# A change to a kernel

A Trainium2 kernel in raw Bass. Each change is traced through the code before it is run; then its result is given, and at the end why.

## The inputs

From the reference program:

~~~python
D_MODEL = 1024
BATCH = 1
SEQ = 256
DEPTH = 1
CHUNK = 64
D_CONV = D_MODEL
CONV_WIDTH = 31
D_SGU = D_MODEL
SGU_BLOCK = 128
SGU_GROUPS = 8
SGU_GROUP_DIM = D_SGU // SGU_GROUPS
D_IN = 2 * D_CONV + 2 * D_SGU + 2 * D_MODEL
SPLITS = (D_CONV, 2 * D_CONV, 2 * D_CONV + 2 * D_SGU, 2 * D_CONV + 2 * D_SGU + D_MODEL)
N_EXPERTS = 32
TOP_K = 4
D_EXPERT = D_MODEL
SWIGLU_LIMIT = 7.0
SWIGLU_ALPHA = 1.702
MOE_BLOCK = 128
LN_EPS = 1e-5
DEEPNORM_ALPHA = float((2 * DEPTH) ** 0.25)
DEEPNORM_BETA = float((8 * DEPTH) ** -0.25)
RET_WIDTH = D_MODEL
RET_HEADS = 8
RET_HEAD_DIM = RET_WIDTH // RET_HEADS
RET_CHUNK = 128
ROPE_BASE = 10000.0
LRU_WIDTH = D_MODEL
LRU_BLOCKS = 8
LRU_BLOCK_DIM = LRU_WIDTH // LRU_BLOCKS
LRU_C = 8.0
CONV_WIDTH_2 = 4
MIX_WIDTH = RET_WIDTH + LRU_WIDTH
IN_SPLITS = (RET_WIDTH, 2 * RET_WIDTH, 3 * RET_WIDTH, 4 * RET_WIDTH, 4 * RET_WIDTH + LRU_WIDTH)
IN_WIDTH = 4 * RET_WIDTH + 2 * LRU_WIDTH
NORM_EPS = 1e-6
DEPTH_3 = 2
N_MIXERS = 2
def setup_inputs(seed=0):
    out = dict(first_inputs(seed))
    for name, value in second_inputs(seed + 1).items():
        if name != "x":
            out[name + "_2"] = value
    for name, value in third_inputs(seed + 2).items():
        if name != "x":
            out[name + "_3"] = value
    return out
def setup_inputs(seed=0):
    import zlib
    import numpy as np
    out = dict(_drawn_inputs(seed))
    spreads = {}
    factors = {'b_in': 6.262,
     'conv_b': 8.0,
     'ln_a_g': 7.749,
     'ln_a_b': 8.0,
     'b_a': 8.0,
     'ln_v_g': 8.0,
     'ln_v_b': 8.0,
     'b_s': 4.489,
     'b_b': 8.0,
     'b_out': 3.607,
     'b_router': 7.708,
     'b_gu': 5.667,
     'b_dn': 8.0,
     'conv_b_2': 2.85,
     'gate_a_b_2': 33.825,
     'gate_x_b_2': 8.0,
     'gla_norm_3': 5.39,
     'gla_head_gain_3': 37.019,
     's5_norm_3': 48.888,
     's5_lam_re_3': 64.0,
     's5_lam_im_3': 32.232,
     's5_log_dt_3': 32.832,
     's5_b_re_3': 45.808,
     's5_b_im_3': 45.088,
     's5_c_re_3': 44.368,
     's5_c_im_3': 45.592,
     's5_b_glu_3': 59.282,
     'final_norm_3': 30.79}
    for name, (base, spread) in spreads.items():
        noise = np.random.default_rng([zlib.crc32(name.encode()), seed]).standard_normal(out[name].shape)
        drawn = base * np.exp(spread * noise) if base else spread * noise
        out[name] = __import__('jax').numpy.asarray(drawn.astype(out[name].dtype))
    for name, factor in factors.items():
        out[name] = (out[name] * factor).astype(out[name].dtype)
    return out
~~~

## The kernel

This version passes the check below. Parts that the changes do not touch are left out, as marked.

~~~python
from contextlib import ExitStack
import numpy as np
import concourse.bass as bass
from concourse import mybir
F32 = mybir.dt.float32
I32 = mybir.dt.int32
U32 = mybir.dt.uint32
ALU = mybir.AluOpType
ACT = mybir.ActivationFunctionType
P = 128
T = 256
TT = T // P
D = 1024
KT = D // P
# ... lines 15 to 17 left out
ROW = TT * D
CONV1, CONV2 = 31, 4
NE, TOPK = 32, 4
BLK = 64
XBLK = 32
XMAX = (T - BLK) // XBLK
# ... lines 24 to 33 left out
C_ID, C_TRI, C_SLOT = 0, 128, 256
C_E = C_SLOT + 4 * P
C_T = C_E + NE
C_N = C_T + T
C_TIE = C_SLOT + P + (XMAX + 1) * XBLK
# ... lines 39 to 43 left out
def constants():
# ... lines 45 to 47 left out
    c[:, C_SLOT:C_SLOT + P] = np.arange(P) % BLK
    c[:, C_SLOT + P:C_SLOT + P + (XMAX + 1) * XBLK] = BLK + np.arange((XMAX + 1) * XBLK)
# ... lines 50 to 138 left out
def build(nc, A, out):
# ... lines 140 to 150 left out
    TB, n = {}, 0
    for name, banks in TRANSPOSES:
        TB[name] = n
        n += banks
    mats = {k: A[k][0] for k in ("w_mod", "w_in", "w_b", "w_a", "w_out", "gla_w_in_3", "gla_w_out_3",
                                 "s5_w_in_3", "s5_w_glu_3", "s5_w_out_3")}
    mats["w_in_2"], mats["w_out_2"] = A["w_in_2"], A["w_out_2"]
    with ExitStack() as ctx:
# ... lines 159 to 164 left out
        BIG = sb("BIG", [P, 10 * ROW])
        X = sb("X", [P, TT, D])[:]
        K = sb("K", [P, C_N])
# ... lines 168 to 178 left out
        OW = sb("OW", [P, T])
        ONES, WGR = OW[:, 0:P], OW[:, P:T].rearrange("p (k r) -> p k r", k=KT)
# ... lines 181 to 184 left out
        PS = ctx.enter_context(nc.psum_tensor("PS", [P, 8, CH], F32))
# ... lines 186 to 193 left out
        ident = K[:, C_ID:C_ID + P]
# ... lines 195 to 202 left out
        tp_ready, tp_copied = sem("tp_ready"), sem("tp_copied")
        var_ready, std_ready = sem("var_ready"), sem("std_ready")
        S = {}
        def ev(name):
            if name not in S:
                S[name] = sem(name)
            return S[name]
# ... lines 210 to 241 left out
        def bt(v):
            return v.unsqueeze(1).to_broadcast([P, TT, v.shape[1]])
# ... lines 244 to 300 left out
        def copy_columns(act, name, dst, kts=KT):
            per = kts // 4
            for b in range(TT * per):
                t, h = b // per, b % per
                act.wait_ge(tp_ready, TB[name] + b + 1)
                act.activation(dst[:, 4 * h:4 * h + 4, t * P:(t + 1) * P],
                               PS[:, 4 + (TB[name] + b) % 2, :].rearrange("p (k t) -> p k t", k=4),
                               ACT.Copy).then_inc(tp_copied, 1)
# ... lines 309 to 311 left out
        def _(sp):
            sp.dma_start(K[:], A["k_const"]).then_inc(const_landed, 16)
# ... lines 314 to 317 left out
            for name, kind, chunks in units:
                if kind == "moe":
# ... lines 320 to 322 left out
                    def load_expert(e, previous):
                        source = e if previous is None else sp.value_load(PERM[0:1, bass.ds(e, 1)], min_val=0, max_val=NE - 1)
                        gu = A["w_gu"][0, bass.ds(source, 1)].rearrange("e (k p) n -> p (e k) n", p=P)
                        dn = A["w_dn"][0, bass.ds(source, 1)].rearrange("e (k p) n -> p (e k) n", p=P)
# ... lines 327 to 340 left out
                    with sp.Fori(1, NE) as e:
# ... lines 342 to 375 left out
        G = BIG[:, E5 + 1536:E5 + 1664].rearrange("p (t s) -> p t s", t=TT)
        GW = BIG[:, E5 + 1664:E5 + 1920].rearrange("p (t s) -> p t s", t=TT)
        SELB = BIG[0:2 * NE, E5 + 1920:E5 + 1920 + BLK]
# ... lines 379 to 388 left out
        GT, SG, UP = (BIG[:, E6 + i * 512:E6 + (i + 1) * 512] for i in range(3))
# ... lines 390 to 394 left out
        WR = BIG[:, E6 + 1792:E6 + 2048].rearrange("p (k e) -> p k e", k=KT)
        BDN = BIG[0:NE, 7 * ROW:7 * ROW + D]
# ... lines 397 to 399 left out
        LG, SEL, WM, POS, OH, BRT = (small(i) for i in range(6))
        SUMS, PW, V8, F8 = small(6), small(7, 2, 2), small(8, 8), small(9, 8)
# ... lines 402 to 409 left out
        OWN_COUNT, PLACED_COUNT, PLACED_EXPERT = PS[0:NE, 1, 0:1], PS[0:1, 2, NE:2 * NE], PS[0:1, 2, 2 * NE:3 * NE]
        WMT = BIG[0:NE, 8 * ROW:8 * ROW + T].rearrange("p (t s) -> p t s", t=TT)
# ... lines 412 to 442 left out
        BD = [a.rearrange("p (h a q s b i) -> p h a q s b i", h=2, a=2, q=2, s=2, b=2)
              for a in (K[:, C_SLOT:C_SLOT + 4 * P], MISC[:, 0:4 * P])]
# ... lines 445 to 449 left out
        iota_n = K[:, C_T:C_T + S5_N]
# ... lines 451 to 471 left out
        def _(pool):
            pool.wait_ge(ev("mod_copied"), 2)
            for n, (name, off, length) in enumerate(VECTORS):
                src = A[name] if len(A[name].shape) == 1 else A[name][0]
                if n >= NV:
                    pool.wait_ge(v_used, n - NV + 1)
# ... lines 478 to 493 stand in the diff
                    pool.wait_ge(ev("block1_done"), 1)
                    for a, w in enumerate(("gate_a_w_2", "gate_x_w_2")):
                        pool.dma_start(GW2[:, a], A[w].rearrange("n i o -> i n o")).then_inc(ev("gate_w_landed"), 16)
                    pool.dma_start(WGR, A["gla_w_in_3"][0][:, 5 * D:5 * D + GLA_R].rearrange("(k p) r -> p k r", p=P)) \
                        .then_inc(ev("tables_landed"), 16)
                    pool.dma_start(MASK, A["k_causal"]).then_inc(ev("tables_landed"), 16)
                    pool.wait_ge(ev("rows_ready"), NORMED["xn"] + TT)
                    pool.dma_start(ROT, A["k_rot"].rearrange("(t p) c -> p t c", p=P)).then_inc(ev("tables_landed"), 16)
                    pool.dma_start(SEG, A["k_seg"]).then_inc(ev("tables_landed"), 16)
                    pool.dma_start(WGU, A["gla_w_gate_up_3"][0]).then_inc(ev("tables_landed"), 16)
                if name == "norm_out_g_2":
                    pool.wait_ge(ev("yl_ready"), 1)
                    pool.dma_start(DEC, A["k_decay"].rearrange("p (h q) -> p h q", h=8)).then_inc(ev("decay_landed"), 16)
                if name == "s5_norm_3":
                    pool.wait_ge(tp_copied, TB["og"] + 8)
                    pool.wait_ge(chunk_done, n5 - 4)
                    for a, w in enumerate(("s5_b_re_3", "s5_b_im_3")):
                        pool.dma_start(BRAW[:, a].rearrange("p g i -> p (g i)"), A[w]).then_inc(ev("s5_bc_landed"), 16)
                    for a, w in enumerate(("s5_c_re_3", "s5_c_im_3")):
                        pool.dma_start(CT[:, a].rearrange("p g i -> p (g i)"), A[w]).then_inc(ev("s5_bc_landed"), 16)
# ... lines 514 to 529 left out
        def _(pe):
# ... lines 531 to 585 left out
            def mod_rows(name, parts=(0, 1)):
# ... lines 587 to 590 left out
                for i in parts:
                    n = c0 + i
                    o = PS[:, 6 + j % 2, i * P:(i + 1) * P]
                    for q in range(4):
                        r = at * KT + 4 * i + q
                        pe.matmul(o[32 * q:32 * q + 32, :], ident[0:48, r:r + 32], BM, start=True, stop=False,
# ... lines 597 to 604 left out
            def head_rows(name, i):
# ... lines 606 to 608 left out
                for q in range(4):
                    r = at * KT + 4 * i + q
                    pe.matmul(o[32 * q:32 * q + 32, :], ident[0:48, r:r + 32], BM, start=True, stop=False,
# ... lines 612 to 619 left out
            def head_columns(i):
                pe.wait_ge(ev("mod_copied"), i + 1)
                for j in range(2):
                    ins = pe.transpose(HEAD_PS[:, j, :], MODROW[:, j, i * P:(i + 1) * P], ident)
# ... lines 624 to 648 left out
            def turn(name, tiles):
                for b, bank in enumerate(tiles):
                    n = TB[name] + b
                    if n >= 2:
                        pe.wait_ge(tp_copied, n - 1)
                    for j, a in enumerate(bank):
                        r, c = a.shape
                        ins = pe.transpose(PS[0:c, 4 + n % 2, j * P:j * P + r], a, ident[0:r, 0:r])
# ... lines 657 to 660 left out
            def row_to_columns(name, t, src):
                for h in range(2):
                    n = TB[name] + 2 * t + h
                    if n >= 2:
                        pe.wait_ge(tp_copied, n - 1)
                    for j in range(4):
                        ins = pe.transpose(PS[:, 4 + n % 2, j * P:(j + 1) * P], src[:, (4 * h + j) * P:(4 * h + j + 1) * P], ident)
                    ins.then_inc(tp_ready, 1)
            def keep_active(bank, count):
                for _ in range(count):
                    pe.matmul(PS[:, bank, 0:T], ident, K[:, C_ID:C_ID + T], start=True, stop=True, skip_group_check=True)
            def columns_ready(name):
                pe.wait_ge(tp_copied, TB[name] + dict(TRANSPOSES)[name])
# ... lines 674 to 711 left out
            def turn_conv(t):
                for h in range(2):
                    n = TB["conv"] + 2 * t + h
                    pe.wait_ge(tp_copied, n - 1)
                    for j in range(4):
                        ins = pe.transpose(PS[:, 4 + n % 2, j * P:(j + 1) * P], cv[:, 4 * h + j, t * P:(t + 1) * P], ident)
# ... lines 718 to 723 left out
            pe.wait_ge(tp_copied, TB["yb"] + 2)
# ... lines 725 to 745 left out
            pe.wait_ge(tp_copied, TB["m"] + 2)
# ... lines 747 to 755 left out
            mod_spread("sc2")
            mod_rows("sh2", (1,))
            mod_spread("sh2")
            mod_rows("g2", (0,))
# ... lines 760 to 766 stand in the diff
                    for q in range(4):
                        k = 4 * i + q
                        ins = pe.matmul(PS[32 * q:32 * q + 32, 6, t * P:(t + 1) * P], WR[:, k, :], H2T[:, k, t * P:(t + 1) * P],
                                        start=i == 0, stop=i == 1, skip_group_check=True)
# ... lines 771 to 777 left out
            def residual_in(q):
                for t in range(TT):
                    pe.matmul(PS[:, 4 + q, t * T:(t + 1) * T], WEIGHTED_ID, X[:, t, q * T:(q + 1) * T],
                              start=t == 0, stop=False, skip_group_check=True)
            def bias_sum(q):
                for t in range(TT):
                    pe.matmul(PS[:, 4 + q, t * T:(t + 1) * T], WMT[:, t, :], BDN[:, q * T:(q + 1) * T],
                              start=False, stop=False, skip_group_check=True)
            residual_in(0)
# ... lines 787 to 804 stand in the diff
            def gather_rows(e, first):
                pe.wait_ge(ev("g_ready"), e + 1)
                if not first:
                    pe.wait_ge(ev("sc_ready"), e)
                for t in range(TT):
                    for h in range(2):
                        ins = pe.matmul(PS[hh[h], 3, :], G[:, t, :], H2[:, t, h * CH:(h + 1) * CH],
                                        start=t == 0, stop=t == TT - 1, skip_group_check=True)
                ins.then_inc(ev("gathered"), 1)
            def turn_rows(e):
                pe.wait_ge(ev("xr_copied"), e + 1)
                for c in range(4):
                    ins = pe.transpose(PS[:, 3, c * P:(c + 1) * P], XR[:, c * P:(c + 1) * P], ident)
                ins.then_inc(ev("xr_turned"), 1)
            def turn_scatter(e):
                pe.wait_ge(ev("xet_ready"), e + 1)
                for t in range(TT):
                    ins = pe.transpose(PS[:, 3, t * P:(t + 1) * P], GW[:, t, :], ident)
                ins.then_inc(ev("scatter_turned"), 1)
            def landed(e, j):
                pe.wait_ge(w_landed[j], e * 16 + 16 * (pre // RING + 1))
            def extra_block(x, e):
# ... lines 827 to 834 left out
                for c in range(2):
                    pe.transpose(PS[:, 3, c * P:(c + 1) * P], XRX[:, c * P:(c + 1) * P], ident)
                for t in range(TT):
                    ins = pe.transpose(PS[:, 3, T + t * P:T + (t + 1) * P], GWX[:, t, :], ident)
# ... lines 839 to 854 left out
                for c in range(2):
                    ins = pe.transpose(PS[:, 2, c * P:(c + 1) * P], ACTVX[:, c * P:(c + 1) * P], ident)
# ... lines 857 to 878 left out
            def extras(e):
# ... lines 880 to 882 left out
                with pe.If(hi - lo > 0):
                    with pe.Fori(lo, hi) as x:
                        pe.wait_ge(ev("sc_ready"), e + 1)
                        extra_block(x, e)
            def gate_bias(e):
                pe.wait_ge(ev("selb_ready"), e + 1)
                for h in range(2):
                    for g in range(2):
                        pe.matmul(PS[hh[h], g, :], SELB[half_rows[g], :], BGU[half_rows[g], h * CH:(h + 1) * CH],
                                  start=True, stop=False, skip_group_check=True)
            def expert(e, last):
                for j in range(KT // 2):
                    landed(e, j)
                    for g in range(2):
                        for k in (2 * j, 2 * j + 1):
                            for h in range(2):
                                ins = pe.matmul(PS[hh[h], g, :], XET[:, k, :], gu_w(k)[:, g * D + h * CH:g * D + (h + 1) * CH],
                                                start=False, stop=k == KT - 1, skip_group_check=True)
                        if k == KT - 1 and g == 0:
                            ins.then_inc(ev("gate_done"), 1)
                    if j < KT // 2 - 1:
                        ins.then_inc(chunk_done, 1)
                ins.then_inc(ev("up_done"), 1)
                extras(e)
                if not last:
                    gather_rows(e + 1, False)
                pe.wait_ge(ev("act_ready"), e + 1)
                for c in range(4):
                    ins = pe.transpose(PS[:, 2, c * P:(c + 1) * P], ACTV[:, c * P:(c + 1) * P], ident)
                    if c == 0:
                        ins.then_inc(chunk_done, 1)
                ins.then_inc(ev("act_turned"), 1)
                if not last:
                    turn_rows(e + 1)
                pe.wait_ge(ev("actt_copied"), e + 1)
                for k in range(KT):
                    if k % 4 == 0:
                        landed(e, 4 + k // 4)
                    for h in range(2):
                        ins = pe.matmul(PS[hh[h], 2, :], ACTT[:, k, :], dn_w(k)[:, h * CH:(h + 1) * CH],
                                        start=k == 0, stop=k == KT - 1, skip_group_check=True)
                    if k == 3:
                        ins.then_inc(chunk_done, 1)
                ins.then_inc(ev("down_done"), 1)
                if not last:
                    turn_scatter(e + 1)
                    gate_bias(e + 1)
                pe.wait_ge(ev("sc_ready"), e + 1)
                pe.wait_ge(ev("ye_copied"), e + 1)
                for t in range(TT):
                    for q in (0, 2, 1, 3):
                        r = hh[q // 2]
                        ins = pe.matmul(PS[:, 4 + q, t * T:(t + 1) * T], SC[r, t * P:(t + 1) * P],
                                        YE[r, (q % 2) * T:(q % 2 + 1) * T], start=False, stop=False, skip_group_check=True)
# ... lines 937 to 940 left out
            gather_rows(0, True)
            pe.wait_ge(ev("sel_ready"), 2)
            pe.matmul(PLACED_COUNT, RANK[:, 0:1], ORDER, start=True, stop=True)
# ... lines 944 to 950 stand in the diff
            for q in range(4):
                bias_sum(q)
            with pe.Fori(0, NE - 1) as e:
                expert(e, False)
            expert(NE - 1, True)
            keep_active(0, 7)
            pe.wait_ge(std_ready, 8)
            keep_active(0, 6)
            pe.wait_ge(ev("row_ready"), 1)
            keep_active(0, 4)
            for t in range(TT):
                pe.wait_ge(ev("rows_ready"), NORMED["xn"] + t + 1)
                row_to_columns("xn", t, row(2)[:, t])
            columns_ready("xn")
            for n_ in ("xl0", "xl1", "gl0", "gl1", "q20", "q21"):
                dense(n_, lhs)
            pe.wait_ge(ev("gate_w_landed"), 32)
            pe.wait_ge(ev("xc_ready"), 1)
            for g in range(8):
                if g >= 2:
                    pe.wait_ge(ev("gates_read"), g - 1)
                for j in range(2):
                    n_ = 2 * (g % 4) + j
# ... lines 974 to 1059 left out
            def turn_head(h):
                pe.wait_ge(ev("og_ready"), h + 1)
                for t in range(TT):
                    n = TB["og"] + 2 * h + t
                    pe.wait_ge(tp_copied, n - 1)
                    for j in range(4):
                        ins = pe.transpose(PS[:, 4 + n % 2, j * P:(j + 1) * P],
                                           OG[t][:, h * GLA_DV + j * P:h * GLA_DV + (j + 1) * P], ident)
# ... lines 1068 to 1076 left out
            def turn_b(ct):
# ... lines 1078 to 1082 left out
                for h in range(2):
                    for a in range(2):
                        ins = pe.transpose(PS[:, 4, (2 * h + a) * P:(2 * h + a + 1) * P],
                                           BD[ct % 2][:, h, a].rearrange("p q s b i -> p (q s b i)"), ident)
# ... lines 1087 to 1203 left out
        def _(act):
            act.dma_start(PC[:], A["k_params"].rearrange("p (a r) -> p a r", a=5)).then_inc(param_landed, 16)
            act.dma_start(BM, A["b_mod"][0].rearrange("(r q) -> r q", q=P)).then_inc(param_landed, 16)
            act.dma_start(X, A["x"][0].rearrange("(t p) d -> p t d", p=P)).then_inc(x_landed, 16)
# ... lines 1208 to 1221 left out
            for i in range(2):
                act.wait_ge(chunk_done, 4 if i else 1)
                act.activation(MODROW[:, 0:2, i * P:(i + 1) * P], PS[:, 6:8, i * P:(i + 1) * P], ACT.Copy) \
                    .then_inc(ev("mod_copied"), 1)
            act.dma_start(WST, A["w_s"].rearrange("j (g i) -> j g i", g=8)).then_inc(ev("ws_landed"), 16)
# ... lines 1227 to 1249 left out
            for b in range(4):
                act.wait_ge(tp_ready, TB["conv"] + b + 1)
                ins = act.activation(vv[:, b // 2, (b % 2) * CH:(b % 2 + 1) * CH], PS[:, 4 + (TB["conv"] + b) % 2, :], ACT.Copy)
                ins.then_inc(tp_copied, 1)
# ... lines 1254 to 1259 left out
            free_unit(act.activation(mod_view(MA), mod_ps("g1"), ACT.Copy), "g1")
# ... lines 1261 to 1280 left out
            act.activation(mod_view(MA)[0:NE], gain[0:NE], ACT.Copy)
            for q in range(4):
                r = slice(XBLK * q, XBLK * (q + 1))
                act.activation(GAIN_Q[r].rearrange("p (q c) -> p q c", q=2), gain[r, 2 * (q % 2):2 * (q % 2) + 2, q // 2], ACT.Copy)
            for h in range(2):
# ... lines 1286 to 1293 stand in the diff
            def extra_block(x):
                act.wait_ge(ev("x_gathered"), x + 1)
                act.activation(XRX, PS[:, 3, 0:T], ACT.Copy).then_inc(ev("x_xr_copied"), 1)
                act.wait_ge(ev("x_gate_clipped"), x + 1)
                act.activation(SG[:, 0:T], GT[:, 0:T], ACT.Sigmoid, scale=1.702).then_inc(ev("x_sig"), 1)
                act.wait_ge(ev("x_act_turned"), x + 1)
                act.activation(ACTTX.rearrange("p (q c) s -> p c q s", c=2),
                               PS[:, 2, 0:T].rearrange("p (c q s) -> p c q s", c=2, q=4), ACT.Copy).then_inc(ev("x_actt_copied"), 1)
                act.wait_ge(ev("x_scattered"), x + 1)
            def extras(e):
                lo = act.value_load(TABI[0:1, 0, bass.ds(e, 1)], min_val=0, max_val=64)
                hi = act.value_load(TABI[0:1, 1, bass.ds(e, 1)], min_val=0, max_val=64)
                with act.If(hi - lo > 0):
                    with act.Fori(lo, hi) as x:
                        extra_block(x)
            def expert(e, last):
                act.wait_ge(ev("gate_clipped"), e + 1)
                act.activation(SG, GT, ACT.Sigmoid, scale=1.702).then_inc(ev("sig_gate"), 1)
                extras(e)
                if not last:
                    copy_rows(e + 1)
                act.wait_ge(ev("act_turned"), e + 1)
                act.activation(ACTT.rearrange("p (h c) s -> p c h s", h=2),
                               PS[:, 2, :].rearrange("p (c h s) -> p c h s", c=4, h=2), ACT.Copy).then_inc(ev("actt_copied"), 1)
            copy_rows(0)
            act.wait_ge(ev("table_ready"), 1)
            with act.Fori(0, NE - 1) as e:
                expert(e, False)
            expert(NE - 1, True)
            act_std(act)
            act_rms(act, X, row(3))
            copy_columns(act, "xn", col(HT))
            def quarter(name):
                return unit_ps(name).rearrange("p a (b t) -> p (a b) t", b=2)
            for i in range(2):
                wait_unit(act, f"xl{i}")
                ins = act.activation(XLC[:, 4 * i:4 * i + 4, :], quarter(f"xl{i}"), ACT.Copy)
# ... lines 1331 to 1353 left out
            for i in range(2):
                wait_unit(act, f"v2{i}")
                ins = act.activation(V2[:, :, i * CH:(i + 1) * CH], unit_ps(f"v2{i}"), ACT.Copy)
# ... lines 1357 to 1366 left out
            for h in range(8):
                act.wait_ge(ev("o_done"), h + 1)
                act.activation(O2[:, :, h * P:(h + 1) * P], PS[:, 4 + h % 2, 0:T].rearrange("p (t e) -> p t e", t=TT),
                               ACT.Copy).then_inc(ev("o_copied"), 1)
# ... lines 1371 to 1377 left out
            act.activation(RT, PS[0:GLA_R, 6, 0:T], ACT.Copy).then_inc(ev("r_copied"), 1)
            wait_unit(act, "gq")
            free_unit(act.activation(GQ, quarter("gq"), ACT.Copy, scale=GLA_DK ** -0.5), "gq")
            wait_unit(act, "gk")
            free_unit(act.activation(GK, quarter("gk"), ACT.Copy), "gk")
# ... lines 1383 to 1394 left out
            for i in range(4):
                wait_unit(act, f"gv{i}")
                free_unit(act.activation(GV[:, :, i * CH:(i + 1) * CH], unit_ps(f"gv{i}"), ACT.Copy), f"gv{i}")
                if i == 1:
                    act.wait_ge(tp_ready, TB["kend"] + 1)
                    act.activation(KR, PS[:, 4 + TB["kend"] % 2, :], ACT.Copy).then_inc(tp_copied, 1)
            for t in range(TT):
                for h in range(GLA_H):
                    act.wait_ge(ev("go_done"), t * GLA_H + h + 1)
                    act.activation(OG[t][:, h * GLA_DV:(h + 1) * GLA_DV], PS[:, t * GLA_H + h, :], ACT.Copy) \
# ... lines 1405 to 1407 left out
            def copy_head(h):
                for t in range(TT):
                    n = TB["og"] + 2 * h + t
                    act.wait_ge(tp_ready, n + 1)
                    act.activation(OGT[:, 4 * h:4 * h + 4, t * P:(t + 1) * P],
                                   PS[:, 4 + n % 2, :].rearrange("p (k t) -> p k t", k=4), ACT.Copy).then_inc(tp_copied, 1)
# ... lines 1414 to 1437 left out
            def rounded(ct):
# ... lines 1439 to 1442 left out
                act.activation(RND_, RND_, ACT.Copy, bias=-MAGIC).then_inc(ev("s5_rounded"), 1)
            def fill_copy(j):
# ... lines 1445 to 1454 left out
                if name[1] == "u":
                    ins = act.activation(U16[:, c, :].rearrange("p m (s n) -> p m s n", s=2), deinterleaved(src), ACT.Copy)
                else:
                    ins = act.activation(Z16[:, c, :], src, ACT.Copy)
# ... lines 1459 to 1462 left out
            def within_copy(ct):
                act.wait_ge(ev("s5_k0"), ct + 1)
                for q in range(PAIRS):
                    r = slice(32 * q, 32 * q + 32)
                    ins = act.activation(KB[ct % 2][r, r], PS[r, 4, 0:32], ACT.Copy)
                ins.then_inc(ev("s5_kb"), 1)
            def spread_b(ct):
                g = ct * PAIRS
                for b in range(2):
                    r = slice(64 * b, 64 * b + 64)
                    for h in range(2):
                        ins = act.activation(BD[ct % 2][r, h, :, :, :, b, :].rearrange("p a q s i -> p a (q s) i"),
                                             BB[r, :, g + 2 * h:g + 2 * h + 2].rearrange("p a q s i -> p a (q s) i"), ACT.Copy)
                ins.then_inc(ev("s5_bd"), 1)
            def stack_u(ct):
                if ct >= 2:
                    act.wait_ge(ev("s5_bu_done"), ct - 1)
                for q in range(PAIRS):
                    for s_ in range(2):
                        r = 64 * (q % 2) + 32 * s_
                        ins = act.activation(UX[ct % 2][r:r + 32, q // 2, :], U16[32 * q:32 * q + 32, ct, s_ * S5_N:(s_ + 1) * S5_N],
                                             ACT.Copy)
                ins.then_inc(ev("s5_stacked"), 1)
            def spread_c(ct):
                for b in range(2):
                    r = slice(64 * b, 64 * b + 64)
                    act.activation(CTW[ct % 2][r, :, :, b, :], CT[r, :, ct * PAIRS:(ct + 1) * PAIRS, :], ACT.Copy)
                act.activation(DSK[ct % 2], ident, ACT.Identity, scale=PC[:, 4, 64 + ct:65 + ct]).then_inc(ev("s5_ctw"), 1)
            def turned_copy(ct):
                act.wait_ge(ev("s5_turned"), ct + 1)
                act.activation(BTW[ct % 2], PS[:, 4, :].rearrange("p (a m) -> p a m", a=4), ACT.Copy).then_inc(ev("s5_btw"), 1)
            def y_out(ct):
                act.wait_ge(ev("s5_out"), ct + 1)
                act.activation(U16[:, ct, :].rearrange("p (n s) -> p s n", s=2),
                               PS[:, 6 + ct % 2, 0:T].rearrange("p (s n) -> p s n", s=2),
                               ACT.Copy if ct < S5_EARLY else ACT.Gelu_apprx_tanh).then_inc(ev("s5_y"), 1)
# ... lines 1499 to 1514 left out
            act.activation(U16[:, 0:1, :].rearrange("p m (s n) -> p m s n", s=2),
                           deinterleaved(PS[:, 2, 0:T].rearrange("p (m t) -> p m t", m=1)), ACT.Copy)
# ... lines 1517 to 1553 left out
        def _(dve):
# ... lines 1555 to 1560 left out
            dve.memset(ONES, 1.0)
            dve.wait_ge(const_landed, 16)
            for q in range(4):
                dve.tensor_copy(SPREAD[:, q, :], ident[:, 32 * q:32 * q + 1].to_broadcast([P, P]))
            dve.drain()
            dve.wait_ge(ev("silu_c_ready"), 1)
            dve.tensor_copy(CB, pcol(R_C, 8).unsqueeze(2).to_broadcast([P, KT, 32])).then_inc(ev("cond_ready"), 1)
# ... lines 1568 to 1590 left out
            dve.wait_ge(tp_copied, TB["h1"] + 4)
# ... lines 1592 to 1619 left out
            dve.wait_ge(tp_ready, TB["h1"] + 4)
# ... lines 1621 to 1693 left out
            dve.wait_ge(tp_copied, TB["conv"] + 4)
# ... lines 1695 to 1757 left out
            dve.tensor_scalar(WEIGHTED_ID, ident, ALPHA, None, ALU.mult)
            for q in range(4):
                r = slice(NE * q, NE * (q + 1))
                dve.tensor_copy(QUARTERS[r], ident[r, r])
# ... lines 1762 to 1768 stand in the diff
            dve.drain()
            for t in range(TT):
                dve.max(V8[:, t, :], LG[:, t, :])
            dve.drain()
# ... lines 1773 to 1783 left out
            iota_e = K[:, C_E:C_E + NE]
            for j in range(TOPK):
                for t in range(TT):
                    if j == 0:
                        dve.tensor_scalar(SEL[:, t, :], iota_e, F8[:, t, j:j + 1], None, ALU.is_equal)
                        dve.tensor_scalar(WM[:, t, :], iota_e, F8[:, t, j:j + 1], E4[:, t, j:j + 1], ALU.is_equal, ALU.mult)
# ... lines 1790 to 1792 left out
                if j:
                    dve.tensor_tensor(SEL, SEL, OH, ALU.add)
                    for t in range(TT):
                        dve.scalar_tensor_tensor(WM[:, t, :], OH[:, t, :], E4[:, t, j:j + 1], WM[:, t, :], ALU.mult, ALU.add)
# ... lines 1797 to 1804 stand in the diff
            dve.drain()
            def one_hot(e, io, pw, g, gw, done):
                dve.tensor_copy(pw[:, 0, :], POS[:, :, bass.ds(e, 1)].rearrange("p t e -> p (t e)"))
                dve.tensor_copy(pw[:, 1, :], WM[:, :, bass.ds(e, 1)].rearrange("p t e -> p (t e)"))
                dve.drain()
                n = g.shape[2]
                wide = io.unsqueeze(1).to_broadcast([P, P // n, n])
                for t in range(TT):
                    dve.tensor_scalar(g[:, t, :], io, pw[:, 0, t:t + 1], None, ALU.is_equal)
                    ins = dve.tensor_scalar(gw[:, t, :].rearrange("p (c s) -> p c s", s=n), wide,
                                            pw[:, 0, t:t + 1], pw[:, 1, t:t + 1], ALU.is_equal, ALU.mult)
                ins.then_inc(done, 1)
            def one_hot_extra(e, j):
                one_hot(e, K[:, bass.ds(j * XBLK + (C_SLOT + P), XBLK)] if not isinstance(j, int) else
                        K[:, C_SLOT + P + j * XBLK:C_SLOT + P + (j + 1) * XBLK], PWX, GX, GWX, ev("x_g_ready"))
            def columns_of(e, own):
                dve.tensor_copy(SELB[0:NE], ident[0:NE, bass.ds(own, 1)].to_broadcast([NE, BLK]))
                dve.tensor_copy(SELB[NE:2 * NE], ident[NE:2 * NE, bass.ds(own + NE, 1)].to_broadcast([NE, BLK])) \
                    .then_inc(ev("selb_ready"), 1)
                dve.wait_ge(ev("xr_turned"), e + 1)
                dve.tensor_copy(XET.rearrange("p (h c) s -> p c h s", h=2),
                                PS[:, 3, :].rearrange("p (c h s) -> p c h s", c=4, h=2)).then_inc(ev("xet_ready"), 1)
            def scatter_of(e):
                dve.wait_ge(ev("scatter_turned"), e + 1)
                dve.tensor_copy(SC, PS[:, 3, 0:T]).then_inc(ev("sc_ready"), 1)
            def swiglu(gate, clipped, sig, up, n, ready, width, dst):
# ... lines 1831 to 1840 stand in the diff
                dve.wait_ge(ev("x_xr_turned"), x + 1)
                dve.tensor_copy(XETX.rearrange("p (q c) s -> p c q s", c=2),
                                PS[:, 3, 0:T].rearrange("p (c q s) -> p c q s", c=2, q=4)).then_inc(ev("x_xet_ready"), 1)
                dve.tensor_copy(SCX, PS[:, 3, T:2 * T]).then_inc(ev("x_scx_copied"), 1)
# ... lines 1845 to 1851 left out
            def placed(e):
                return dve.value_load(PERM[0:1, bass.ds(e, 1)], min_val=0, max_val=NE - 1)
            def extras(e):
                lo = dve.value_load(TABI[0:1, 0, bass.ds(e, 1)], min_val=0, max_val=64)
                hi = dve.value_load(TABI[0:1, 1, bass.ds(e, 1)], min_val=0, max_val=64)
                with dve.If(hi - lo > 0):
                    own = placed(e)
                    with dve.Fori(lo, hi) as x:
                        extra_block(x, own, nc.s_assert_within(x - lo + 1, 1, XMAX))
            def expert(e, last):
                if not last:
                    following = placed(e + 1)
                    one_hot(following, K[:, C_SLOT:C_SLOT + BLK], PW, G, GW, ev("g_ready"))
                swiglu(ev("gate_done"), ev("gate_clipped"), ev("sig_gate"), ev("up_done"), e + 1, ev("act_ready"), CH,
                       ACTV)
                extras(e)
                if not last:
                    columns_of(e + 1, following)
                    one_hot_extra(following, 0)
                dve.wait_ge(ev("down_done"), e + 1)
                dve.tensor_tensor(YE, PS[:, 2, :], GAIN_H, ALU.mult).then_inc(ev("ye_copied"), 1)
                dve.drain()
                dve.wait_ge(ev("scattered"), e + 1)
                if not last:
                    scatter_of(e + 1)
            one_hot(0, K[:, C_SLOT:C_SLOT + BLK], PW, G, GW, ev("g_ready"))
            dve.tensor_copy(RANK[:, 0:1], OWN_COUNT)
            dve.scalar_tensor_tensor(KEY, pos[0:NE, 2, :], float(NE), K[0:NE, C_TIE:C_TIE + NE], ALU.mult, ALU.add)
            dve.scalar_tensor_tensor(RANK[:, 1:2], OWN_COUNT, float(NE), K[0:NE, C_OWN:C_OWN + 1], ALU.mult, ALU.add)
            dve.drain()
            dve.tensor_scalar(ABOVE, KEY, RANK[:, 1:2], None, ALU.is_gt)
            dve.drain()
            dve.tensor_tensor_scan(KEY, ONES[0:NE, 0:NE], ABOVE, 0.0, ALU.mult, ALU.add)
            dve.drain()
            dve.tensor_scalar(ORDER, K[0:NE, C_PLACE:C_PLACE + NE], KEY[:, NE - 1:NE], None, ALU.is_equal)
# ... lines 1887 to 1893 stand in the diff
            dve.drain()
            for j in range(1, XMAX):
                dve.scalar_tensor_tensor(nx, cnt, float(BLK + j * XBLK), nx, ALU.is_gt, ALU.add)
                dve.drain()
            dve.tensor_tensor_scan(TABF[:, 1, :], ONES[0:1, 0:NE], nx, 0.0, ALU.mult, ALU.add)
# ... lines 1899 to 1909 left out
            with dve.Fori(0, NE - 1) as e:
                expert(e, False)
            expert(NE - 1, True)
# ... lines 1913 to 1929 left out
            for t in range(TT):
                row_in(dve.scalar_tensor_tensor(X[:, t, :], X[:, t, :], RS[:, t:t + 1], vec, ALU.mult, ALU.add))
            dve.drain()
            dve.sem_inc(v_used, 1)
# ... lines 1934 to 1940 stand in the diff
            dve.tensor_tensor(LS[:, 1], LS[:, 1], LS[:, 0], ALU.mult)
            dve.drain()
            dve.tensor_scalar(LS[:, 3], LS[:, 2], 0.0, None, ALU.is_equal)
            dve.drain()
# ... lines 1945 to 1972 left out
            def rotary(name, dst, i):
                wait_unit(dve, name)
                for t in range(TT):
# ... lines 1976 to 1978 left out
                    cos = ROT[:, t, 0:64].unsqueeze(1).to_broadcast([P, 4, 64])
                    sin = ROT[:, t, 64:128].unsqueeze(1).to_broadcast([P, 4, 64])
# ... lines 1981 to 2071 left out
            for h in range(GLA_H):
                b = BC[:, h, :].rearrange("p (n c) -> p n c", c=GLA_C)
                ins = dve.tensor_tensor(LA[:, h, :].rearrange("p (n c) -> p n c", c=GLA_C),
                                        b[:, :, GLA_C - 1:GLA_C].to_broadcast([P, 4, GLA_C]), b, ALU.subtract)
# ... lines 2076 to 2089 left out
            for c in (ca, cb):
                dve.copy_predicated(att8[c, :, c], MASK[c].unsqueeze(1).to_broadcast([GLA_C, 8, GLA_C]), raw8[c, :, c])
# ... lines 2092 to 2191 left out
            def over_inputs(a):
                return a.unsqueeze(2).to_broadcast([P, S5_G, S5_I])
# ... lines 2194 to 2252 left out
            for ct in range(S5_CT):
# ... lines 2254 to 2256 left out
                for q in range(PAIRS):
                    r_ = RR2[:, ct * PAIRS + q:ct * PAIRS + q + 1].to_broadcast([P, S5_N])
# ... lines 2259 to 2283 left out
INPUTS = ["x", "c", "w_mod", "b_mod", "w_in", "b_in", "conv_w", "conv_b", "ln_a_g", "ln_a_b", "w_a", "b_a",
          "ln_v_g", "ln_v_b", "w_s", "b_s", "w_b", "b_b", "w_out", "b_out", "post1_g", "post1_b", "w_router",
          "b_router", "w_gu", "b_gu", "w_dn", "b_dn", "post2_g", "post2_b", "norm_in_g_2", "w_in_2", "conv_w_2",
# ... lines 2287 to 2316 left out
def kernel(**inputs):
# ... lines 2318 to 2320 left out
    arrays, A = {}, {}
    laid = {n: inputs[n] for n in INPUTS if n not in PACKED or n == "b_in"}
    laid.update(constants(), k_params=packed({n: np.asarray(inputs[n]) for n in PACKED}))
    for name, a in laid.items():
# ... lines 2325 to 2332 left out
        A[name] = nc.dram_tensor(f"in_{name}", a.shape, mybir.dt.from_np(a.dtype), kind="ExternalInput").ap()
    out = nc.dram_tensor("out", (1, T, D), F32, kind="ExternalOutput").ap()
    build(nc, A, out)
    r = run_bass_kernel_spmd(nc, [arrays], core_ids=[0])
    return r.results[0]["out"]
~~~

## The check

Each version is built for the chip and then run in the instruction-level simulator with its race detector on. The run must end, and the outputs must be finite and agree with the reference within bounds. A version can fail by a data race, a semaphore race, a deadlock, NaN or inf, wrong values, a read of memory that it has not written, or a refusal by the build. The simulator fills memory that was never written with NaN and refuses most reads of bytes that still belong to an earlier tile. The race detector takes semaphore waits and drains, with what follows from them, as order. Queue order serves between TensorE's matmuls and transposes, except in the row-tile case below; on another engine it does not order a compute instruction's write after an earlier compute instruction's read, whatever the distance. It also counts as data races, when nothing orders them, two engines on one PSUM bank and 32-partition quadrant, reads included; two matmuls from different row tiles of one tiling mode into one bank and quadrant; and two Pool instructions in which different Q7 cores both read or both write the same 16 partitions, the cores being counted from each operand's start partition. A wait on an engine's compute instruction covers its earlier compute instructions. Most reads of SBUF or PSUM bytes last written under another tensor's name are refused, padding included.

## Change 1, to the kernel above

~~~diff
--- before.py
+++ after.py
@@ -478,16 +478,17 @@
                 pool.dma_start(V[:, n % NV, 0:length], src[off:off + length].unsqueeze(0).to_broadcast([P, length])) \
                     .then_inc(v_landed[n % NV], 16)
                 if name == "post1_b":
+                    pool.wait_ge(tp_copied, TB["m"] + 4)
+                    pool.dma_start(WR, A["w_router"][0].rearrange("(k p) e -> p k e", p=P)).then_inc(ev("moe_small_landed"), 16)
+                    pool.dma_start(BRT[:, 0, :], A["b_router"][0].unsqueeze(0).to_broadcast([P, NE])) \
+                        .then_inc(ev("moe_small_landed"), 16)
+                    pool.dma_start(BDN, A["b_dn"][0]).then_inc(ev("moe_small_landed"), 16)
                     pool.wait_ge(ev("x1_ready"), 1)
                     for g in range(2):
                         pool.dma_start(BGU[g * NE:(g + 1) * NE], A["b_gu"][0][:, g * D:(g + 1) * D]) \
-                            .then_inc(ev("moe_small_landed"), 16)
-                    pool.dma_start(BDN, A["b_dn"][0]).then_inc(ev("moe_small_landed"), 16)
-                    pool.dma_start(WR, A["w_router"][0].rearrange("(k p) e -> p k e", p=P)).then_inc(ev("moe_small_landed"), 16)
-                    pool.dma_start(BRT[:, 0, :], A["b_router"][0].unsqueeze(0).to_broadcast([P, NE])) \
-                        .then_inc(ev("moe_small_landed"), 16)
+                            .then_inc(ev("gain_landed"), 16)
                     pool.wait_ge(unit_free[UNIT["g2"][0] % 2], UNIT["g2"][0] // 2 + 1)
-                    pool.wait_ge(ev("moe_small_landed"), 80)
+                    pool.wait_ge(ev("moe_small_landed"), 48)
                     pool.tensor_tensor(BDN, BDN, MA[0:NE], ALU.mult).then_inc(ev("exp_then_bias"), 1)
                     pool.dma_start(TAB2[:], A["norm_in_g_2"].unsqueeze(0).to_broadcast([P, D])).then_inc(ev("gain_landed"), 16)
                 if name == "post2_b":
@@ -760,7 +761,7 @@
             for t in range(TT):
                 pe.wait_ge(ev("rows_ready"), NORMED["h2"] + t + 1)
                 row_to_columns("h2", t, H2[:, t])
-            pe.wait_ge(ev("moe_small_landed"), 80)
+            pe.wait_ge(ev("moe_small_landed"), 48)
             for t in range(TT):
                 pe.wait_ge(tp_copied, TB["h2"] + 2 * t + 2)
                 for i in range(2):
@@ -787,18 +788,20 @@
             residual_in(1)
             mod_spread("g2")
             pe.wait_ge(ev("sel_ready"), 1)
-            pos = PS[:, 7, 0:3 * NE].rearrange("p (a e) -> p a e", a=3)
+            pos = PS[:, 1, NE:4 * NE].rearrange("p (a e) -> p a e", a=3)
             pe.matmul(pos[:, 0, :], K[:, C_TRI:C_TRI + P], SEL[:, 0, :], start=True, stop=True)
             pe.matmul(pos[:, 1, :], K[:, C_TRI:C_TRI + P], SEL[:, 1, :], start=True, stop=False)
             pe.matmul(pos[:, 1, :], ONES, SEL[:, 0, :], start=False, stop=True)
             pe.matmul(pos[:, 2, :], ONES, SEL[:, 0, :], start=True, stop=False)
             pe.matmul(pos[:, 2, :], ONES, SEL[:, 1, :], start=False, stop=True)
             for t in range(TT):
-                pe.matmul(OWN_COUNT, SEL[:, t, :], ONES[:, 0:1], start=t == 0, stop=t == TT - 1)
-            for t in range(TT):
-                ins = pe.transpose(PS[0:NE, 7, P + t * P:P + (t + 1) * P], WM[:, t, :], ident)
+                ins = pe.matmul(OWN_COUNT, SEL[:, t, :], ONES[:, 0:1], start=t == 0, stop=t == TT - 1)
+            ins.then_inc(ev("pos_done"), 1)
+            for t in range(TT):
+                ins = pe.transpose(PS[0:NE, 0, t * P:(t + 1) * P], WM[:, t, :], ident)
             ins.then_inc(ev("pos_done"), 1)
             residual_in(2)
+            residual_in(3)
             hh = [slice(0, BLK), slice(BLK, 2 * BLK)]
             qq = [slice(XBLK * q, XBLK * (q + 1)) for q in range(4)]
             half_rows = [slice(g * NE, (g + 1) * NE) for g in range(2)]
@@ -944,7 +947,7 @@
             pe.matmul(PLACED_EXPERT, K[0:NE, C_OWN + 1:C_OWN + 2], ORDER, start=True, stop=True).then_inc(ev("pos_done"), 1)
             turn_rows(0)
             pe.wait_ge(ev("wmt_ready"), 1)
-            residual_in(3)
+            pe.wait_ge(ev("gain_landed"), 32)
             gate_bias(0)
             turn_scatter(0)
             pe.wait_ge(ev("exp_then_bias"), 2)
@@ -1286,8 +1289,8 @@
                 r = slice(BLK * h, BLK * (h + 1))
                 ins = act.activation(GAIN_H[r].rearrange("p (q c) -> p q c", q=4), gain[r, :, h], ACT.Copy)
             free_unit(ins, "g2")
-            act.wait_ge(ev("pos_done"), 1)
-            act.activation(WMT, PS[0:NE, 7, P:P + T].rearrange("p (t s) -> p t s", t=TT), ACT.Copy).then_inc(ev("wmt_ready"), 1)
+            act.wait_ge(ev("pos_done"), 2)
+            act.activation(WMT, PS[0:NE, 0, 0:T].rearrange("p (t s) -> p t s", t=TT), ACT.Copy).then_inc(ev("wmt_ready"), 1)
             def copy_rows(e):
                 act.wait_ge(ev("gathered"), e + 1)
                 act.activation(XR, PS[:, 3, :], ACT.Copy).then_inc(ev("xr_copied"), 1)
@@ -1762,7 +1765,7 @@
             dve.drain()
             dve.wait_ge(ev("logits_done"), 1)
             dve.tensor_copy(LOGITS_T, PS[:, 6, 0:T]).then_inc(ev("routed"), 1)
-            dve.wait_ge(ev("moe_small_landed"), 80)
+            dve.wait_ge(ev("moe_small_landed"), 48)
             dve.wait_ge(ev("logits_done"), 2)
             dve.tensor_tensor(LG, PS[:, 6, T:T + 2 * NE].rearrange("p (t e) -> p t e", t=TT),
                               BRT[:, 0:1, :].to_broadcast([P, TT, NE]), ALU.add)
@@ -1797,8 +1800,7 @@
                     dve.drain()
             dve.sem_inc(ev("sel_ready"), 1)
             dve.wait_ge(ev("pos_done"), 1)
-            dve.wait_ge(ev("wmt_ready"), 1)
-            pos = PS[:, 7, 0:3 * NE].rearrange("p (a e) -> p a e", a=3)
+            pos = PS[:, 1, NE:4 * NE].rearrange("p (a e) -> p a e", a=3)
             dve.scalar_tensor_tensor(POS, pos[:, 0:2, :], 1.0, SEL, ALU.add, ALU.mult)
             dve.drain()
             dve.tensor_scalar_add(POS, POS, -1.0)
@@ -1831,10 +1833,10 @@
                 w = slice(0, width)
                 dve.wait_ge(gate, n)
                 dve.tensor_scalar(GT[:, w], PS[:, 0, w], 7.0, None, ALU.min).then_inc(clipped, 1)
+                dve.wait_ge(sig, n)
+                dve.tensor_tensor(GT[:, w], GT[:, w], SG[:, w], ALU.mult)
                 dve.wait_ge(up, n)
                 dve.tensor_scalar(UP[:, w], PS[:, 1, w], -7.0, 7.0, ALU.max, ALU.min)
-                dve.wait_ge(sig, n)
-                dve.tensor_tensor(GT[:, w], GT[:, w], SG[:, w], ALU.mult)
                 dve.drain()
                 dve.scalar_tensor_tensor(dst, UP[:, w], 1.0, GT[:, w], ALU.add, ALU.mult).then_inc(ready, 1)
             def extra_block(x, e, j):
@@ -1887,7 +1889,7 @@
             dve.drain()
             dve.sem_inc(ev("sel_ready"), 1)
             columns_of(0, 0)
-            dve.wait_ge(ev("pos_done"), 2)
+            dve.wait_ge(ev("pos_done"), 3)
             dve.tensor_copy(PERM, PLACED_EXPERT)
             cnt, nx = PLACED_COUNT, TABF[:, 0, :]
             dve.tensor_scalar(nx, cnt, float(BLK), None, ALU.is_gt)
@@ -1934,7 +1936,7 @@
             dve.sem_inc(ev("block1_done"), 1)
             def row_done(ins):
                 ins.then_inc(ev("rows_ready"), 1)
-            dve.wait_ge(ev("gain_landed"), 16)
+            dve.wait_ge(ev("gain_landed"), 48)
             rms_scale(dve, row(2), X, TAB2[:], row_done)
             dve.wait_ge(ev("lam_ln"), 1)
             dve.tensor_scalar(LS[:, 2], LS[:, 0], 1.0, -1.0, ALU.add, ALU.add)
~~~

### Trace

1. The hunks in order.
- Pool: WR, BRT and BDN loads move from `x1_ready` up to `tp_copied` TB["m"]+4. The two BGU loads now increment `gain_landed`. The `moe_small_landed` target falls from 80 to 48.
- PE router: waits for 48.
- PE positions: `pos` moves from bank 7 to bank 1, columns 32..127. The count gets its own `pos_done`. The WM transposes move to bank 0. `residual_in(3)` (bank 7) moves up.
- PE before `gate_bias(0)`: `residual_in(3)` goes and `gain_landed` 32 comes in.
- ACT: WMT waits for `pos_done` 2 and reads bank 0.
- DVE router: waits for 48.
- DVE positions: the `wmt_ready` wait is dropped and `pos` is read in bank 1.
- DVE swiglu: the gate product moves ahead of the `up` wait.
- DVE: `pos_done` 3 ahead of PERM.
- DVE: `gain_landed` 48 ahead of `rms_scale`.

2. Counts. WR, BRT and BDN give 3 x 16 = 48, a full total for every `moe_small_landed` wait. `pos_done` gets 1 (count), 2 (WM transposes), 3 (PLACED_EXPERT), all from TensorE, whose instructions complete in program order; the waits at 1, 2 and 3 match. `gain_landed` gets 32 from BGU and 16 from TAB2, so the DVE wait for 48 is a full total.

3. Early loads: are the bytes of WR, BDN and BRT still in use at `tp_copied` TB["m"]+4? WR lies at E6+1792, BDN at 7*ROW, BRT in `small(5)`. The previous owners of these ranges are in left-out lines, so this cannot be decided here.

4. Bank 1: does `pos` disturb OWN_COUNT? `pos` covers columns 32..127 and OWN_COUNT column 0. Each `pos` slice finishes its group before the next `start=True`, and OWN_COUNT opens last. Its start clears written-bits, not data, so finished sums stay. PLACED_COUNT and PLACED_EXPERT are in bank 2. The DVE read of `pos` follows `pos_done` 1, attached to the last count matmul. That closes the layout.

5. Bank 0: ACT reads WMT from it after `pos_done` 2. The next write there is `gate_bias(0)`, after PE's `wmt_ready` wait. DVE reads bank 1 meanwhile, a different bank. Bank 7 is written by `residual_in(3)` and no longer holds `pos`. This closes as far as it is printed.

6. Swiglu: `GT` is multiplied by `SG` after `sig`, and ACT reads GT before raising `sig`. UP comes after `up`, then a drain, then the product. The in-place GT product follows the min that wrote GT, and the wait for `sig` covers that min because ACT waited for `clipped`. No gap.

7. The removed DVE wait `dve.wait_ge(ev("wmt_ready"), 1)`: what else did it order? ACT's queue is: the gain activations reading `gain`, `free_unit(ins, "g2")`, then WMT with `wmt_ready`. The `gain` reads are seven: `mod_view(MA)[0:NE]`, four for GAIN_Q, two for GAIN_H. Since `free_unit` for "g2" hangs on the last of them, `gain` is the PSUM result of `mod_spread("g2")`, whose binding line is left out. A wait on WMT's activation covers those reads. With the wait gone, DVE goes from `pos_done` 1 through POS to `one_hot(0, ...)` and `g_ready` without hearing from ACT.

8. Which banks hold g2? Its 1024 fp32 columns fill two banks, and unit slots alternate by `UNIT["g2"][0] % 2`; the unit view's definition is left out. In the old code OWN_COUNT was written in bank 1 right after `mod_spread("g2")`, with only `sel_ready` 1 between. That places g2 away from bank 1, hence in banks 2 and 3. If it were in 0 and 1 instead, the new `pos` and WM transposes would land on it even sooner.

9. What writes bank 3 next? `gather_rows(0, True)` has `pe.wait_ge(ev("g_ready"), e + 1)`, skips the `sc_ready` wait, and issues `pe.matmul(PS[hh[h], 3, :], ...)` over partitions 0..63 and 64..127, all four quadrants. PE's own `wmt_ready` wait stands after `turn_rows(0)`, too late. Old chain: gain reads, WMT, `wmt_ready`, DVE, `g_ready`, matmul. New chain: PE's count, `pos_done` 1, DVE, `g_ready`, matmul.

10. Can another signal carry ACT's progress? ACT's exp feeds E4 before `sel_ready` 1. `exp_then_bias` has two contributors, exp and Pool's BDN product, and Pool's waits for `unit_free` of g2. For a wait of 1 to mean exp, exp must come before the gain copies on ACT, so what `exp_then_bias` 1 tells DVE of ACT stops at exp. PE's g2 spread precedes the `sel_ready` wait and says only that the write is done. The printed DVE lines from `pos_done` to `g_ready` wait on nothing else. So PE's write of bank 3 is not ordered after ACT's reads of bank 3. The Trainium skill's PSUM page says TensorE and ScalarE on one bank and quadrant must be kept apart by semaphore. This is a data race in the detector's terms, even where timing happens to separate them.

11. `gain_landed` 32 on PE: can another increment meet it? BGU's two loads and TAB2's load are all Pool DMAs on this semaphore. Between them Pool waits for `unit_free` and `moe_small_landed` 48, neither of which covers BGU. One BGU load plus TAB2 also makes 32. The skill's DMA page states that one queue gives no completion order and that two in-flight DMAs sharing a semaphore can satisfy a count early. So the wait does not prove both BGU halves are in, and `gate_bias(0)` reads BGU after it. This is a semaphore race, a second fault.

12. Weighing. Two faults stand. The bank 3 conflict arises at `gather_rows(0, True)`, which PE issues before its `gain_landed` wait, so it is met first. It rests on `gain` being the g2 unit in PSUM, which the `free_unit` line supports. The `gain_landed` ambiguity comes a little later and is the main rival. The forecast is a data race, with a semaphore race next.

Verdict before the run: it fails with a data race (chance of passing: 7 in 100).

### Result

The version failed with a semaphore race.

~~~text
SemaphoreRace: PE (I-1725) waits for semaphore $126 gain_landed >= 32, which can be met by Pool (I-485) (incremented it to 16), Pool (I-486) (incremented it to 32) and also by Pool (I-486) (incremented it to 32), Pool (I-490) (incremented it to 48): on hardware the wait may pass after either.
~~~

## Trying a fix

Step 11 found it: $126 is gain_landed, I-1725 PE's wait for 32, I-485 and I-486 likely the BGU loads, I-490 TAB2's. Holding TAB2's issue until 32 orders its increment. Steps 7 to 10 also stand: PE's wmt_ready wait must precede gather_rows(0, True).

~~~diff
--- before.py
+++ after.py
@@ -491,4 +491,5 @@
                     pool.wait_ge(ev("moe_small_landed"), 48)
                     pool.tensor_tensor(BDN, BDN, MA[0:NE], ALU.mult).then_inc(ev("exp_then_bias"), 1)
+                    pool.wait_ge(ev("gain_landed"), 32)
                     pool.dma_start(TAB2[:], A["norm_in_g_2"].unsqueeze(0).to_broadcast([P, D])).then_inc(ev("gain_landed"), 16)
                 if name == "post2_b":
@@ -942,4 +943,5 @@
                 ins.then_inc(ev("scattered"), 1)
             pe.wait_ge(unit_free[UNIT["g2"][0] % 2], UNIT["g2"][0] // 2 + 1)
+            pe.wait_ge(ev("wmt_ready"), 1)
             gather_rows(0, True)
             pe.wait_ge(ev("sel_ready"), 2)
@@ -947,5 +949,4 @@
             pe.matmul(PLACED_EXPERT, K[0:NE, C_OWN + 1:C_OWN + 2], ORDER, start=True, stop=True).then_inc(ev("pos_done"), 1)
             turn_rows(0)
-            pe.wait_ge(ev("wmt_ready"), 1)
             pe.wait_ge(ev("gain_landed"), 32)
             gate_bias(0)
~~~

TAB2's increment now comes after both BGU increments that PE counts, so only those can meet 32, and DVE's 48 stays a full total. The moved wait orders ACT's gain reads before PE writes banks 3 and 2. ACT needs only pos_done 2, already signalled by PE, so no cycle arises. No semaphore is added. The main risk is a race from the early WR, BRT and BDN loads, whose former owners are not printed. Chance of passing: 82 in 100.

The patched version passed the check.

The run confirms, though not on a chip, that holding TAB2's issue cures the semaphore race; the overlap of its load with BGU's goes. The `wmt_ready` move was not tested alone. "Steps 7 to 10 also stand" is false, and so is the claim that PE's `wmt_ready` wait must precede `gather_rows(0, True)`. The patch's own context prints `pe.wait_ge(unit_free[UNIT["g2"][0] % 2], UNIT["g2"][0] // 2 + 1)` just ahead of `gather_rows(0, True)`, and `free_unit(ins, "g2")` hangs on ACT's last read of `gain`. That order was there without the move, which adds unneeded order and gives up gathering before WMT's copy. "ACT needs only pos_done 2" counts printed waits: g2's is left out.

## Why change 1 failed

A wait for part of a semaphore's total proves its loads landed only if every other increment is ordered after the wait or after the increments it counts. The message states the ambiguity; the Trainium skill's DMA page gives the ground: completion does not follow issue order. On a chip, `gate_bias(0)` could read a half of BGU that has not landed. Before the change `moe_small_landed` 80, all five loads, protected it.

The trace in hindsight. Step 11 found the reported fault, with the right pairing, but step 12 ranked it second. It put first the conflict of steps 8 to 10, which is not there. The new chain in step 9 lacks a wait of PE's own, and the conclusion of step 10, that PE's write of bank 3 is not ordered after ACT's reads, is false. So "Two faults stand" in step 12 is false too.

The wait stood in a part left out of the first listing, lines 937 to 940, which change 1 does not touch; the context of the fix prints it. It is PE's wait for the `unit_free` of g2, directly before `gather_rows(0, True)`. `free_unit(ins, "g2")` sits on the last gain copy, and a wait on an engine's compute instruction covers its earlier compute instructions, so all seven reads are ordered before the gather, whatever banks `gain` has. The body of `free_unit` is left out; its increment is read from its name and its call. No run had the first half of the patch alone. Step 12 should have put first the fault that needs no left-out line: three increments of 16 on `gain_landed` and a wait at 32.

To carry over. When a change moves DMAs onto a semaphore that a later DMA also increments, check whether each partial-total wait could be met by a different subset of them, and rank a fault the printed increments settle above one that needs left-out lines to hold no wait.
